# A change to a kernel

A Trainium2 kernel in raw Bass. Each change is traced through the code before it is run; then its result is given, and at the end why.

## The inputs

From the reference program:

~~~python
D_MODEL = 1024
BATCH = 1
SEQ = 1024
DEPTH = 1
DEC_BATCH = 1
DEC_SEQ = 64
PAST_LEN = 512
CHUNK = 64
EPS = 1e-6
GLA_HEADS = 4
GLA_DK = 64
GLA_DV = 128
GLA_RANK = 16
GLA_TAU = 16.0
FOX_HEADS = 8
FOX_DH = 64
MEM_HEADS = 4
MEM_DH = 128
N_MEM = 256
N_BRANCH = 3
BRANCH_W = 512
Q_BLOCK = 128
PEER_HEADS = 8
N_KEYS = 128
N_EXPERTS = N_KEYS * N_KEYS
PEER_TOPK = 16
PEER_DKEY = 256
PEER_DHALF = PEER_DKEY // 2
PEER_TOK_BLOCK = 128
IN_SIZES = (GLA_HEADS * GLA_DK, GLA_HEADS * GLA_DK, GLA_HEADS * GLA_DV, GLA_HEADS * GLA_DV, GLA_RANK,
            FOX_HEADS * FOX_DH, FOX_HEADS * FOX_DH, FOX_HEADS * FOX_DH, FOX_HEADS,
            MEM_HEADS * MEM_DH, N_BRANCH * D_MODEL)
IN_TOTAL = sum(IN_SIZES)
kernel_name = "hybrid_gla_fox_mem_peer_stream_step"
~~~

The reference program's inputs, by name, type and shape:

~~~text
x_prompt: float32 [1, 1024, 1024]
x_sample: float32 [1, 64, 1024]
mem_prompt: float32 [1, 256, 1024]
cache_fox_k: float32 [1, 1, 512, 8, 64]
cache_fox_v: float32 [1, 1, 512, 8, 64]
cache_fox_logf: float32 [1, 1, 512, 8]
state_gla: float32 [1, 1, 4, 64, 128]
cache_mem_k: float32 [1, 1, 256, 4, 128]
cache_mem_v: float32 [1, 1, 256, 4, 128]
g_attn: float32 [1, 1024]
w_in: float32 [1, 1024, 6680]
gla_w_a2: float32 [1, 16, 256]
gla_b_a: float32 [1, 256]
gla_g_out: float32 [1, 128]
fox_b_f: float32 [1, 8]
fox_g_q: float32 [1, 64]
fox_g_k: float32 [1, 64]
mem_g_q: float32 [1, 128]
mem_g_in: float32 [1, 1024]
mem_w_kv: float32 [1, 1024, 1024]
mem_g_k: float32 [1, 128]
w_branch: float32 [1, 3, 512, 1024]
w_out: float32 [1, 1024, 1024]
g_ffn: float32 [1, 1024]
peer_w_q: float32 [1, 1024, 2048]
peer_sub_keys: float32 [1, 8, 2, 128, 128]
peer_u: float32 [1, 16384, 1024]
peer_v: float32 [1, 16384, 1024]
~~~

## The kernel

This version passes the check below. Parts that the changes do not touch are left out, as marked.

~~~python
import concourse.bass as bass
from concourse import mybir
from contextlib import ExitStack
F32 = mybir.dt.float32
U32 = mybir.dt.uint32
I32 = mybir.dt.int32
ALU = mybir.AluOpType
ACT = mybir.ActivationFunctionType
AX = mybir.AxisListType
D = 1024
DT = D // 128
SEQ, SAMPLE_T, PAST = 1024, 64, 512
TOKENS = SEQ + SAMPLE_T
TILES = SEQ // 128
NT = TILES + 1
PAST_TILES = PAST // 128
EPS = 1e-6
CHUNK = 64
GH, GDK, GDV, GRANK = 4, 64, 128, 16
GLA_TAU = 16.0
FH, FD = 8, 64
AD = FD + 2
MH, MD, NMEM = 4, 128, 256
MT = NMEM // 128
BW = 512
BRANCHES = 3
HEADS, TOPK, NK = 8, 16, 128
NEG = -3.0e38
MASKED = -1.0e30
P_COLS = 3608
P_CHUNKS = 8
PW = P_COLS // P_CHUNKS
FV, FF = 2576, 3088
CQ, CK, CV, CG, CA, CFQ, CFK, CFF, CMQ, C_COLS = 0, 256, 512, 1024, 1536, 1552, 2064, 2576, 2584, 3096
AREA = 21504
RING = 8
PAIR = 2
GROUPS = ([0, 1, 2], [3, 4, 5], [6, 7, 8])
GATE_COLS = BRANCHES * DT * 128 + BRANCHES * 4 * 128
PRE_MEM, PRE_STEPS = 6, 6 + 2 * HEADS + 1
def width_of(t):
    return 128 if t < TILES else SAMPLE_T
def rows(t):
    return slice(t * 128, t * 128 + width_of(t))
def first_of(g):
    return GROUPS[g][0]
def tokens_of(g):
    return sum(width_of(t) for t in GROUPS[g])
def past_blocks(t):
    return t if t < TILES else PAST_TILES
def two_rounds(t):
    return past_blocks(t) + 1 > 4
def pairs_of(i):
    return 8 if i < TILES else 4
def pair_index(i, r, q):
    return (i * HEADS + r) * 8 + q if i < TILES else TILES * HEADS * 8 + r * 4 + q
ALL_PAIRS = [(i, r, q) for i in range(NT) for r in range(HEADS) for q in range(pairs_of(i))]
ALL_HEADS = [(i, r) for i in range(NT) for r in range(HEADS)]
def pick_at(i, r, q):
    n = i * HEADS + r
    if i == TILES:
        n += 2
    elif n == TILES * HEADS - 1:
        n += 1 + q // 4
    else:
        n += 1
        if q >= 4:
            return None, None
    return (n, q % 4) if n < len(ALL_HEADS) else (None, None)
def weight_items():
    items, fresh = [], [0]
    for g in range(len(GROUPS)):
        items += [("in", g, k) for k in range(P_CHUNKS)]
        fresh.append(len(items))
        items += [("gate", g, k) for k in range(DT)]
        items += [("out", g, n) for n in range(2)]
        items += [("sco", g, n) for n in range(4)]
    return items, fresh
ITEMS, FRESH = weight_items()
ITEM = {item: k for k, item in enumerate(ITEMS)}
def mixer_steps(t):
    steps = [("mix", t, k) for k in range(8)]
    if two_rounds(t):
        steps.append(("fox", t, 0, 0))
        for k in range(1, FH + 1):
            steps += [("fox", t, k, 0), ("fox", t, k, 1)]
        steps.append(("fox", t, FH + 1, 1))
    else:
        steps += [("fox", t, k, 0) for k in range(FH + 2)]
    return steps + [("mix", t, 8), ("mix", t, 9)]
def front_steps(g):
    n = len(GROUPS[g])
    steps = [(("in_prep", g, p), 3.0) for p in range(n + 1)]
    steps += [(("in_unit", g, k, j), 6.0) for k in range(P_CHUNKS) for j in range(n)]
    for t in GROUPS[g]:
        if t == TILES:
            steps.append((("past", -1, 0), 2.0))
            steps += [(("past", u, k), 2.0) for u in range(PAST_TILES) for k in range(2)]
        steps += [(s, 3.0) for s in mixer_steps(t)]
    steps += [(("gate", g, k, b), 12 * tokens_of(g) / 600.0) for k in range(DT) for b in range(BRANCHES)]
    steps += [(("out", g, p), 7.0) for p in range(2 * n + 1)]
    steps += [(("sco", g, k, j), 7.0) for k in range(4) for j in range(n)]
    return steps
def make_plan():
    front = front_steps(0)
    late = 3 * len(GROUPS[0])
    first, rest = front[:-late], front[-late:]
    plan = [(None, [s]) for s, _ in first]
    for e in range(PRE_STEPS):
        plan[e + 2] = (("pre", e), plan[e + 2][1])
    plan.append((("start",), []))
    for g in range(len(GROUPS)):
        pairs = [("pair", i, r, q) for i in GROUPS[g] for r in range(HEADS) for q in range(pairs_of(i))]
        ahead = (rest if g == 0 else []) + (front_steps(g + 1) if g + 1 < len(GROUPS) else [])
        total = sum(w for _, w in ahead)
        slots = len(pairs) - 2 * pairs_of(GROUPS[g][-1])
        done, k = 0.0, 0
        for n, pair in enumerate(pairs):
            beside = []
            while k < len(ahead) and done + ahead[k][1] / 2 <= total * (n + 1) / slots:
                beside.append(ahead[k][0])
                done += ahead[k][1]
                k += 1
            plan.append((pair, beside))
        assert k == len(ahead)
    plan.append((("end",), []))
    return plan
PLAN = make_plan()
def rows_apart():
    rows = []
    for expert, beside in PLAN:
        if expert and expert[0] == "pair":
            _, i, r, q = expert
            long = any(step[0] in ("in_unit", "gate", "out", "sco") for step in beside)
            two = long and not (r == 0 and q == 0)
            rows.append(() if i >= GROUPS[-1][0] else (0, 1) if two else (1,))
    return rows
APART = rows_apart()
APART_BEFORE = [sum(len(x) for x in APART[:n]) for n in range(len(APART) + 1)]
SUMMED_BEFORE = [sum(len(x) < PAIR for x in APART[:n]) for n in range(len(APART) + 1)]
def apart(n):
    return APART[n]
def apart_before(n):
    return APART_BEFORE[n]
def summed_before(n):
    return SUMMED_BEFORE[n]
class Scope:
    def __init__(self, nc, ctx, tag):
        self.nc, self.ctx, self.tag, self.sems = nc, ctx, tag, []
    def sb(self, name, shape, dt=F32):
        return self.ctx.enter_context(self.nc.sbuf_tensor(f"{self.tag}_{name}", shape, dt))
    def pb(self, name, shape, dt=F32):
        return self.ctx.enter_context(self.nc.psum_tensor(f"{self.tag}_{name}", shape, dt))
    def sem(self, name):
        self.sems.append(self.ctx.enter_context(self.nc.semaphore(f"{self.tag}_{name}")))
        return self.sems[-1]
    def retire(self):
        ids = sorted(x.num for x in self.sems)
        assert ids == list(range(ids[0], ids[-1] + 1))
        with self.nc.Block() as block:
            @block.gpsimd
            def _(pool):
                pool.sem_clear(range(ids[0], ids[-1] + 1))
def constants(nc, c):
    with nc.Block() as block:
        s = c.sem("const")
        @block.gpsimd
        def _(pool):
            n = [0]
            def step(ins):
                n[0] += 1
                ins.then_inc(s, 1)
                pool.wait_ge(s, n[0])
# ... lines 174 to 202 left out
def h3(ap, h):
    return ap.rearrange("p (h d) -> p h d", h=h)
def layer(nc, c, t_in, outs, dram, ctx):
# ... lines 206 to 208 left out
    attT, S, carry = c.attT, c.S, c.carry
    V = sb("V", [128, TILES, BW])
# ... lines 211 to 215 left out
    def flat(at, n, parts=128):
        assert at + n <= AREA
        return c.area[:parts, at:at + n]
    def cube(at, a, b, parts=128):
        return flat(at, a * b, parts).rearrange("p (a b) -> p a b", a=a)
    W_COLS = GATE_COLS
    W = [flat(k * W_COLS, W_COLS) for k in range(2)]
# ... lines 223 to 229 left out
    P = flat(0, C_COLS)
# ... lines 231 to 243 left out
    PT = [cube(A0 + 2048, 8, 128), cube(A0 + 7680, 8, 128)]
# ... lines 245 to 264 left out
    ring = c.ring
# ... lines 266 to 288 left out
    def rcube(at, a, b):
        return rflat[:, at:at + a * b].rearrange("p (a b) -> p a b", a=a)
# ... lines 291 to 297 left out
    def rw_place(r):
        return rw[r // 4 % 2][:, :, r % 4 * NK:(r % 4 + 1) * NK]
# ... lines 300 to 304 left out
    proj, hT_sp, x1, h_sp, sc_sp, rw_sp, kT_sp, mkT_sp = dram
# ... lines 306 to 350 left out
    def units_in(g):
        return 8 * (first_of(g) + len(GROUPS[g]))
    def in_unit(g, k, j):
        return 8 * first_of(g) + k * len(GROUPS[g]) + j
    def sco_unit(g, k, j):
        return 4 * first_of(g) + k * len(GROUPS[g]) + j
    def every(total, ring_size, k):
        return (total - k + ring_size - 1) // ring_size
    def item_used(item):
        kind, g, k = item
        n, t0 = len(GROUPS[g]), first_of(g)
        if kind == "in":
            return s_mm, 8 * t0 + (k + 1) * n
        if kind == "gate":
            return s_gmm, 24 * g + 3 * (k + 1)
        if kind == "out":
            return s_omm, 2 * (t0 + n) - 1 + k
        return s_cmm, 4 * t0 + (k + 1) * n
    def item_ready(item):
        k = ITEM[item]
        return s_w[k % 2], 16 * (k // 2 + 1)
    def k_store(t):
        return s_kTput[t % 2], 16 * (t // 2 + 1)
    def trail(front, experts):
        left = []
        for expert, beside in PLAN:
            if expert and expert[0] in experts:
                experts[expert[0]](*expert[1:])
            for step in left:
                front[step[0]](*step[1:])
            left = []
            for step in beside:
                if step[0] in ("in_unit", "gate", "sco") and expert and expert[0] == "pair":
                    left.append(step)
                elif step[0] in front:
                    for old in left:
                        front[old[0]](*old[1:])
                    left = []
                    front[step[0]](*step[1:])
    def walk(front, experts, front_first):
        for expert, beside in PLAN:
            if not front_first and expert and expert[0] in experts:
                experts[expert[0]](*expert[1:])
            for step in beside:
                if step[0] in front:
                    front[step[0]](*step[1:])
            if front_first and expert and expert[0] in experts:
                experts[expert[0]](*expert[1:])
    @block.sync
    def _(sp):
        def load_item(k):
            item = ITEMS[k]
            kind, g, n = item
            if k >= 2:
                used, value = item_used(ITEMS[k - 2])
                sp.wait_ge(used, value)
            w = W[k % 2]
            if kind == "in":
                sp.dma_start(w[:, 0:DT * PW], t_in["w_in1"][n]).then_inc(s_w[k % 2], 16)
            elif kind == "gate":
                sp.dma_start(w[:, 0:GATE_COLS], t_in["w_gb"][n]).then_inc(s_w[k % 2], 16)
            elif kind == "sco":
                if g == 0 and n == 0:
                    for r in range(2):
                        sp.wait_ge(s_rw[r], 32)
                sp.dma_start(w[:, 0:4096], rw_sp[n]).then_inc(s_w[k % 2], 16)
            else:
                sp.dma_start(w[:, 0:4096].rearrange("p (a b) -> p a b", a=DT),
                             t_in["w_out"][:, n * 512:(n + 1) * 512].rearrange("(a p) n -> p a n", p=128))\
                    .then_inc(s_w[k % 2], 16)
        def open_run(item):
            k = ITEM[item]
            if k in FRESH:
                load_item(k)
                load_item(k + 1)
        def next_item(item):
            k = ITEM[item] + 2
            if k < len(ITEMS) and not (k in FRESH or (k - 1) in FRESH):
                load_item(k)
        def scores_stored(g):
            for k in range(3):
                sp.wait_ge(s_cput[k], 16 * every(4 * (first_of(g) + len(GROUPS[g])), 3, k))
        def load_x(t):
            sp.dma_start(xt[t % 2][:width_of(t), :], t_in["x_all"][rows(t), :]).then_inc(s_x[t % 2], 16)
        def pre_loads():
            sp.dma_start(m_x[:, :, :], t_in["mem"].rearrange("(a p) d -> p a d", p=128)).then_inc(s_pre, 16)
            for n in range(2):
                sp.dma_start(m_w[n][:, :, :], t_in["w_kv"][:, n * 512:(n + 1) * 512].rearrange(
                    "(a p) n -> p a n", p=128)).then_inc(s_pkv, 16)
            for dst, src, n in ((m_g[:, :], t_in["mem_g_in"], D), (m_gk[:, :], t_in["mem_g_k"], MD),
                                (wa2[:, :], t_in["gla_w_a2"][0], None), (ba_bc[:, :], t_in["gla_b_a"], 256),
                                (go_bc[:, :], t_in["gla_g_out"], GDV), (bf_bc[:, :], t_in["fox_b_f"], FH),
                                (gq_bc[:, :], t_in["fox_g_q"], FD), (gk_bc[:, :], t_in["fox_g_k"], FD),
                                (gm_bc[:, :], t_in["mem_g_q"], MD)):
                sp.dma_start(dst, src if n is None else src[0:1, :].broadcast_to([128, n])).then_inc(s_pre, 16)
        def in_prep(g, p):
            t0, n = first_of(g), len(GROUPS[g])
            if p == 0:
                if g:
                    scores_stored(g - 1)
                    for t in GROUPS[g - 1]:
                        sp.wait_ge(s_spill[t % 2], 32 * (t // 2 + 1))
                load_x(t0)
                sp.dma_start(g_bc[:, :], t_in["g_attn"][0:1, :].broadcast_to([128, D])).then_inc(s_gin, 16)
                if n > 1:
                    load_x(t0 + 1)
                open_run(("in", g, 0))
                if g == 0:
                    pre_loads()
            elif p + 1 < n:
                sp.wait_ge(s_h, t0 + p)
                load_x(t0 + p + 1)
            if p == n:
                sp.wait_ge(s_hT, t0 + n)
                N = tokens_of(g)
                sp.dma_start(hT_sp3[:, :, t0 * 128:t0 * 128 + N], hT_in[:, :, 0:N]).then_inc(s_hTput, 16)
        def in_unit_(g, k, j):
            t = GROUPS[g][j]
            u, T = in_unit(g, k, j), width_of(t)
            if j == len(GROUPS[g]) - 1:
                next_item(("in", g, k))
            sp.wait_ge(s_ev[u % 2], u // 2 + 1)
            sp.dma_start(proj[rows(t), k * PW:(k + 1) * PW], p_out[u % 4][:T, :]).then_inc(s_put[u % 4], 16)
        def projected(g):
            sp.wait_ge(s_mm, units_in(g))
            for k in range(4):
                sp.wait_ge(s_put[k], 16 * every(units_in(g), 4, k))
            sp.wait_ge(s_hTput, 16 * (g + 1))
        def load_P(t):
            T = width_of(t)
            sp.dma_start(P[:T, 0:CFF], proj[rows(t), 0:CFF]).then_inc(s_P, 16)
            sp.dma_start(P[:T, CFF:C_COLS], proj[rows(t), FF:P_COLS]).then_inc(s_P, 16)
            slot = t if t < TILES else PAST_TILES
            if t == TILES:
                sp.wait_ge(s_pv, FH * TILES)
                sp.wait_ge(s_vout, 16 * TILES)
            sp.dma_start(V[:T, slot, :], proj[rows(t), FV:FV + BW]).then_inc(s_P, 16)
        def load_keys(t, h):
            n = past_blocks(t)
            if n:
                sp.dma_start(kTs[h % 2][:, 0:n * 128], kT_sp[t // TILES, h, :, 0:n * 128]).then_inc(s_ks[h % 2], 16)
        def keys_stored(t):
            if t == TILES:
                sp.wait_ge(*k_store(TILES + PAST_TILES - 1))
            elif t:
                sp.wait_ge(*k_store(t - 1))
        def mix(t, k):
            T = width_of(t)
            g = next(g for g in range(len(GROUPS)) if t in GROUPS[g])
            if k == 0 and t == first_of(g):
                projected(g)
                load_P(t)
                sp.wait_ge(s_pst, 48)
                sp.dma_start(mkT[:, :, :].rearrange("p h k -> p (h k)"), mkT_sp[:, :]).then_inc(s_mkv, 16)
                sp.dma_start(mv[:, :, :], outs["mem_v"].rearrange("(a p) n -> p a n", p=128)).then_inc(s_mkv, 16)
            if k == 2:
                k_dst, v_dst = (outs["k_p"], outs["v_p"]) if t < TILES else (outs["k_s"], outs["v_s"])
                r = rows(t) if t < TILES else slice(0, T)
                slot = t if t < TILES else PAST_TILES
                sp.wait_ge(s_P, 48 * (t + 1))
                sp.dma_start(v_dst[r, :], V[:T, slot, :]).then_inc(s_vout, 16)
                sp.wait_ge(s_kn, t + 1)
                sp.dma_start(h3(k_dst[r, :], FH), k_aug[:T, :, 0:FD]).then_inc(s_kout, 16)
            if k == 3:
                lf_dst = outs["lf_p"] if t < TILES else outs["lf_s"]
                r = rows(t) if t < TILES else slice(0, T)
                sp.wait_ge(s_ls, t + 1)
                sp.dma_start(lf_dst[r, :], ls[:T, 256:264]).then_inc(s_lfout, 16)
            if k == 4:
                sp.wait_ge(s_trk, t + 1)
                sp.wait_ge(s_kout, 16 * (t + 1))
                keys_stored(t)
                load_keys(t, 0)
                load_keys(t, 1)
                if t < TILES:
                    sp.wait_ge(s_kT, t + 1)
                    done, _ = k_store(t)
                    sp.dma_start(kT_sp[0].rearrange("h r k -> r h k")[:, :, t * 128:(t + 1) * 128], kTt[:, :, :])\
                        .then_inc(done, 16)
            if k == 7 and t + 1 < NT and t + 1 in GROUPS[g]:
                if t + 1 < TILES:
                    sp.wait_ge(s_ogl, t + 1)
                    load_P(t + 1)
            if k == 7 and t == GROUPS[g][-1]:
                sp.wait_ge(s_ogl, t + 1)
                load_item(ITEM["gate", g, 0])
            if k == 9:
                if t == TILES - 1:
                    sp.wait_ge(s_S2, TILES)
                    sp.dma_start(outs["st_p"].rearrange("h d e -> d h e"), S[0][:, :, :]).then_inc(s_sout, 16)
                if t == TILES:
                    sp.wait_ge(s_S1, NT)
                    sp.dma_start(outs["st_s"].rearrange("h d e -> d h e"), S[1][:, :, :]).then_inc(s_sout, 16)
        def fox(t, k, sub):
            if sub == 0 and k + 2 < FH and past_blocks(t):
                sp.wait_ge(s_qk, FH * t + k + 1)
                load_keys(t, k + 2)
        def past(u, k):
            def load(n):
                sp.dma_start(k_aug[:, :, 0:FD], h3(t_in["fox_k"][n * 128:(n + 1) * 128, :], FH)).then_inc(s_ck, 16)
                sp.dma_start(ls[:, 256:264], t_in["fox_logf"][n * 128:(n + 1) * 128, :]).then_inc(s_ck, 16)
            if u < 0:
                sp.wait_ge(s_ofox, TILES)
                sp.wait_ge(s_kout, 16 * TILES)
                sp.wait_ge(s_lfout, 16 * TILES)
                load(0)
                sp.dma_start(mk[:, :, :], t_in["cache_mem_k"].rearrange("(a p) n -> p a n", p=128)).then_inc(s_mem2, 16)
                sp.dma_start(mv[:, :, :], t_in["cache_mem_v"].rearrange("(a p) n -> p a n", p=128)).then_inc(s_mem2, 16)
                sp.wait_ge(s_vout, 16 * TILES)
                sp.dma_start(V[:, 0:PAST_TILES, :], t_in["fox_v"].rearrange("(a p) n -> p a n", p=128))\
                    .then_inc(s_V2, 16)
                load_P(TILES)
                sp.wait_ge(s_sout, 16)
                sp.dma_start(S[0][:, :, :], t_in["state_gla"].rearrange("h d e -> d h e")).then_inc(s_S0, 16)
            elif k == 1:
                if u + 1 < PAST_TILES:
                    sp.wait_ge(s_ptrk, u + 1)
                    load(u + 1)
                sp.wait_ge(s_pkT, u + 1)
                done, _ = k_store(TILES + u)
                sp.dma_start(kT_sp[1].rearrange("h r k -> r h k")[:, :, u * 128:(u + 1) * 128], kTt[:, :, :])\
                    .then_inc(done, 16)
        def gate(g, k, b):
            t0, n, N = first_of(g), len(GROUPS[g]), tokens_of(g)
            if k == 0 and b == 0:
                sp.wait_ge(s_oT, 3 * (t0 + n))
                sp.wait_ge(s_vout, 16 * (t0 + n))
                sp.wait_ge(s_kout, 16 * (t0 + n))
                sp.wait_ge(s_lfout, 16 * (t0 + n))
                last = min(t0 + n - 1, TILES - 1)
                sp.wait_ge(*k_store(last))
                if last:
                    sp.wait_ge(*k_store(last - 1))
                load_item(ITEM["gate", g, 1])
                sp.dma_start(g_hT[:, :, 0:N], hT_sp3[:, :, t0 * 128:t0 * 128 + N]).then_inc(s_hTl, 16)
            if b == BRANCHES - 1:
                next_item(("gate", g, k))
        def out_(g, p):
            t0, n = first_of(g), len(GROUPS[g])
            j, half = p // 2, p % 2
            def load(j):
                t = GROUPS[g][j]
                sp.dma_start(xy[t % 2][:width_of(t), :], t_in["x_all"][rows(t), :]).then_inc(s_xo[t % 2], 16)
            if p == 0:
                sp.wait_ge(s_gmm, 24 * (g + 1))
                sp.wait_ge(s_mix, 8 * (g + 1))
                sp.dma_start(gf_bc[:, :], t_in["g_ffn"][0:1, :].broadcast_to([128, D])).then_inc(s_gf, 16)
                for j in range(min(2, n)):
                    load(j)
            elif half == 1:
                t = GROUPS[g][j]
                T = width_of(t)
                if j == n - 1:
                    next_item(("out", g, 0))
                    next_item(("out", g, 1))
                sp.wait_ge(s_x1, t + 1)
                sp.dma_start(x1[rows(t), :], xy[t % 2][:T, :]).then_inc(s_spill[t % 2], 16)
                sp.wait_ge(s_h2, t + 1)
                sp.dma_start(h_sp[rows(t), :], hn[t % 2][:T, :]).then_inc(s_spill[t % 2], 16)
                if j + 2 < n:
                    sp.wait_ge(s_spill[t % 2], 32 * (t // 2 + 1))
                    load(j + 2)
        def sco_(g, k, j):
            t = GROUPS[g][j]
            T, v = width_of(t), sco_unit(g, k, j)
            if j == len(GROUPS[g]) - 1:
                next_item(("sco", g, k))
            sp.wait_ge(s_cev[v % 2], v // 2 + 1)
            sp.dma_start(sc_sp[rows(t), k * 512:(k + 1) * 512], sco[v % 3][:T, :]).then_inc(s_cput[v % 3], 16)
        def load_sc(n):
            i, r = ALL_HEADS[n]
            g = next(g for g in range(len(GROUPS)) if i in GROUPS[g])
            v = sco_unit(g, r // 2, i - first_of(g))
            sp.wait_ge(s_cput[v % 3], 16 * (v // 3 + 1))
            sp.dma_start(sc[n % 2][:width_of(i), :], sc_sp[rows(i), r * 256:(r + 1) * 256]).then_inc(s_sc[n % 2], 16)
        def load_h(i):
            T = width_of(i)
            if i >= 2:
                sp.wait_ge(s_dot, pair_index(i - 1, 0, 0))
            sp.wait_ge(s_spill[i % 2], 32 * (i // 2 + 1))
            sp.dma_start(h_cur[i % 2][:T, :], h_sp[rows(i), :]).then_inc(s_hcur, 16)
            if i == TILES:
                sp.dma_start(h_cur[i % 2][T:2 * T, :], h_sp[rows(i), :]).then_inc(s_hcur, 16)
        def load_x1(i):
            if i >= 2:
                sp.wait_ge(s_out, 16 * (i - 1))
            sp.wait_ge(s_spill[i % 2], 32 * (i // 2 + 1))
            sp.dma_start(ysb[i % 2][:width_of(i), :], x1[rows(i), :]).then_inc(s_xres, 16)
        def load_wq(r):
            sp.dma_start(wq[r % 3][:, :], t_in["w_qT"][r * 128:(r + 1) * 128, :]).then_inc(s_wq[r % 3], 16)
        def pre(e):
            if e == 5:
                sp.wait_ge(s_pp, 4)
                sp.dma_start(skT[:, :, :], t_in["sub_kT"].rearrange("h c k -> c h k")).then_inc(s_psk, 16)
                for r in range(3):
                    load_wq(r)
            if e == 6:
                sp.wait_ge(s_pe, 4)
                sp.dma_start(outs["mem_k"].rearrange("(a p) n -> p a n", p=128), m_kn[:, :, :]).then_inc(s_pst, 16)
                sp.dma_start(outs["mem_v"].rearrange("(a p) n -> p a n", p=128), m_mv[:, :, :]).then_inc(s_pst, 16)
            if e == 7:
                sp.wait_ge(s_pe, 5)
                sp.dma_start(mkT_sp[:, :], m_mkT[:, :]).then_inc(s_pst, 16)
            r = e - PRE_MEM
            if r >= 1:
                if r + 2 < 16:
                    sp.wait_ge(s_pp, e - 1)
                    load_wq(r + 2)
                if r % 4 == 0:
                    sp.wait_ge(s_pe, e - 1)
                    n = r // 4 - 1
                    sp.dma_start(rw_sp[n], rw[n % 2][:, :, :].rearrange("p a b -> p (a b)")).then_inc(s_rw[n % 2], 16)
        def start():
            load_sc(0)
            load_sc(1)
            load_h(0)
            load_x1(0)
        def store_y(i):
            sp.wait_ge(s_yev, i + 1)
            sp.dma_start(outs["y"][rows(i), :], ysb[i % 2][:width_of(i), :]).then_inc(s_out, 16)
        def pair(i, r, q):
            n = i * HEADS + r
            if q == 0:
                if r == 0 and i:
                    store_y(i - 1)
                if n + 2 < len(ALL_HEADS):
                    sp.wait_ge(s_sfree, n + 1)
                    load_sc(n + 2)
                if r == HEADS - 1 and i + 1 < NT:
                    load_x1(i + 1)
                    load_h(i + 1)
        def end():
            store_y(NT - 1)
            sp.wait_ge(s_out, 16 * NT)
            sp.wait_ge(s_sout, 32)
            sp.wait_ge(s_vout, 16 * NT)
            sp.wait_ge(s_kout, 16 * NT)
            sp.wait_ge(s_lfout, 16 * NT)
# ... lines 689 to 692 left out
    def _(pe):
        mm_ = nc.tensor.matmul
        tr_ = nc.tensor.transpose
        def in_prep(g, p):
            if p == 0:
                return
            j = p - 1
            t = GROUPS[g][j]
            T = width_of(t)
            pe.wait_ge(s_h, t + 1)
            if t:
                pe.wait_ge(s_hT, t)
            for dt in range(DT):
                ins = tr_(PA[:, dt * 128:dt * 128 + T], ht[t % 2][:T, dt * 128:(dt + 1) * 128], c.ident[:T, :T])
            ins.then_inc(s_tr, 1)
        def in_unit_(g, k, j):
            t = GROUPS[g][j]
            T, u = width_of(t), in_unit(g, k, j)
            if j == 0:
                pe.wait_ge(*item_ready(("in", g, k)))
                if k == 0:
                    pe.wait_ge(s_hT, first_of(g) + len(GROUPS[g]))
            if u >= 4:
                pe.wait_ge(s_ev[u % 2], u // 2 - 1)
# ... lines 717 to 721 left out
        def forget_sums(T):
            mm_(PC[:T, 0:FH], c.upto[:T, :T], ls[:T, 256:264], start=True, stop=True)
            return mm_(PC[:, FH:2 * FH], c.ones[:T, :], ls[:T, 256:264], start=True, stop=True)
        def keys_transposed(T):
            for h in range(FH):
                ins = tr_(PB[:AD, h * 128:h * 128 + T], k_aug[:T, h, :], c.ident[:T, :T])
            return ins
        def mix(t, k):
            T = width_of(t)
# ... lines 731 to 834 left out
        def fox(t, k, sub):
# ... lines 836 to 867 left out
            def values(h):
                if h == 0:
                    pe.wait_ge(s_omem, t + 1)
                    if t == TILES:
                        pe.wait_ge(s_V2, 16)
                pe.wait_ge(s_PT[0], FH * t + h + 1)
                if two:
                    pe.wait_ge(s_PT[1], FH * (t - 4) + h + 1)
                for b in range(n + 1):
                    ins = mm_(PC[:T, 512 + h * FD:512 + (h + 1) * FD], PT[h % 2][:widths[b], b, :T],
                              V[:widths[b], b, h * FD:(h + 1) * FD], start=b == 0, stop=b == n)
                ins.then_inc(s_pv, 1)
            if sub == 0:
                if 1 <= k <= FH:
                    transposed(k - 1, 0)
                if k < FH:
                    scores(k)
            if sub == 1 and k <= FH:
                transposed(k - 1, 1)
            if sub == (1 if two else 0) and k >= 2:
                values(k - 2)
        def past(u, k):
# ... lines 890 to 907 left out
        def gate(g, k, b):
# ... lines 909 to 911 left out
            if k == 0:
                if b == 0:
                    pe.wait_ge(s_hTl, 16 * (g + 1))
                pe.wait_ge(s_oT, 3 * (first_of(g) + len(GROUPS[g])))
            if u >= 3:
                pe.wait_ge(s_gm, u - 2)
# ... lines 918 to 925 left out
        def out_(g, p):
            t0, n = first_of(g), len(GROUPS[g])
            j, half = p // 2, p % 2
            if half == 0 and j:
                t = GROUPS[g][j - 1]
                T = width_of(t)
# ... lines 932 to 937 left out
            if j < n:
                t = GROUPS[g][j]
                T = width_of(t)
                if p < 2:
                    pe.wait_ge(s_mix, 8 * (g + 1))
                    pe.wait_ge(*item_ready(("out", g, half)))
                if half == 0 and j >= 2:
                    pe.wait_ge(s_x1, t - 1)
                w = W[ITEM["out", g, half] % 2]
# ... lines 947 to 950 left out
        def sco_(g, k, j):
            t = GROUPS[g][j]
            t0, n = first_of(g), len(GROUPS[g])
            T, v = width_of(t), sco_unit(g, k, j)
            if j == 0:
# ... lines 956 to 999 left out
        def pair(i, r, q):
            n = pair_index(i, r, q)
            T = width_of(i)
            if r == 0 and q == 0 and i:
                pe.wait_ge(s_yev, i)
            rows_here = [k for k in range(PAIR) if k not in apart(n)]
# ... lines 1006 to 1008 left out
            for k in rows_here:
                j = (n * PAIR + k) % RING
                for e in range(2):
                    ins = mm_(p_y[:T, e * 512:(e + 1) * 512], diag[:, j, :T],
                              ring[:, j, D + e * 512:D + (e + 1) * 512],
                              start=r == 0 and q == 0 and k == 0, stop=True, skip_group_check=True)
            ins.then_inc(s_vdone, 1)
        walk({"in_prep": in_prep, "in_unit": in_unit_, "mix": mix, "fox": fox,
              "past": past, "gate": gate, "out": out_, "sco": sco_}, {"pre": pre, "pair": pair}, True)
    @block.scalar
    def _(act):
        n_chain, n_weigh = [0], [0]
        def link(ins):
            n_chain[0] += 1
            ins.then_inc(s_al, 1)
            act.wait_ge(s_al, n_chain[0])
        a_ = nc.scalar.activation
        def in_prep(g, p):
            n = len(GROUPS[g])
            if p < n:
                t = GROUPS[g][p]
                T = width_of(t)
# ... lines 1031 to 1034 left out
            if p:
                t = GROUPS[g][p - 1]
                T = width_of(t)
# ... lines 1038 to 1040 left out
        def in_unit_(g, k, j):
            t = GROUPS[g][j]
            T, u = width_of(t), in_unit(g, k, j)
            if u % 2 == 0:
                act.wait_ge(s_mm, u + 1)
                if u >= 4:
                    act.wait_ge(s_put[u % 4], 16 * (u // 4))
                nc.scalar.copy(p_out[u % 4][:T, :], banks[2 + u % 4][:T, :PW]).then_inc(s_ev[0], 1)
        def mix(t, k):
            T = width_of(t)
            if k == 1:
                act.wait_ge(s_P, 48 * (t + 1))
                a_(sq[:T, :], P[:T, CFQ:CFQ + 2 * BW], ACT.Square).then_inc(s_msqs, 1)
                a_(sqm[:T, :], P[:T, CMQ:CMQ + BW], ACT.Square).then_inc(s_msqs, 1)
                act.wait_ge(s_gam, t + 1)
                nc.scalar.copy(gaT[:, :T], PC[:GRANK, :T]).then_inc(s_gaT, 1)
                act.wait_ge(s_ss, t + 1)
                a_(st[:T, 20:36], st[:T, 0:16], ACT.Sqrt, bias=c.eps[:T, :], scale=1.0 / FD)
                a_(st[:T, 36:40], st[:T, 16:20], ACT.Sqrt, bias=c.eps[:T, :], scale=1.0 / MD).then_inc(s_st, 1)
            if k == 2:
                act.wait_ge(s_z, t + 1)
                link(a_(zb[:T, :], z[:T, :], ACT.Abs))
                link(a_(zb[:T, :], zb[:T, :], ACT.Exp, scale=-1.0))
                a_(zb[:T, :], zb[:T, :], ACT.Ln, bias=c.one[:T, :]).then_inc(s_zb, 1)
            if k == 3:
                act.wait_ge(s_trm, t + 1)
                nc.scalar.copy(mqT[:, :, :T], h3(PB[:, 0:512], MH)[:, :, :T]).then_inc(s_mqT, 1)
                act.wait_ge(s_cum, t + 1)
                a_(eb[:T, 0, :], PA[:T, 0:256], ACT.Exp)
                a_(eb[:T, 1, :], PA[:T, 0:256], ACT.Exp, scale=-1.0)
                a_(eb[:T, 2, :], PA[:T, 256:512], ACT.Exp)
                a_(ebl[:, :], PA[:GDK, 512:520], ACT.Exp).then_inc(s_eb, 1)
            if k == 4:
                act.wait_ge(s_trq, t + 1)
                nc.scalar.copy(qT[:, :, :T], h3(PA[:AD, :], FH)[:, :, :T]).then_inc(s_qT, 1)
                act.wait_ge(s_mmax, t + 1)
                for h in range(MH):
                    ins = a_(pm[:T, h, :], PC[:T, h * NMEM:(h + 1) * NMEM], ACT.Exp, bias=mstat[:T, h:h + 1],
                             accum_out=mstat[:T, MH + h:MH + h + 1])
                ins.then_inc(s_pm, 1)
            if k == 5:
                act.wait_ge(s_trg, t + 1)
                nc.scalar.copy(qkdT[:, :, :T], h3(PA[:GDK, :], 2 * GH)[:, :, :T]).then_inc(s_gT, 1)
                act.wait_ge(s_trp, t + 1)
                nc.scalar.copy(pmT[:, :, :T], h3(PB[:, :], MH * MT)[:, :, :T]).then_inc(s_pmT, 1)
                a_(sig[:T, :], P[:T, CG:CG + BW], ACT.Sigmoid).then_inc(s_msqs, 1)
            if k == 7:
                act.wait_ge(s_og, t + 1)
                a_(sqm[:T, :], PC[:T, 0:512], ACT.Square).then_inc(s_gsq, 1)
                act.wait_ge(s_gss, t + 1)
                a_(st[:T, 44:48], st[:T, 40:44], ACT.Sqrt, bias=c.eps[:T, :], scale=1.0 / GDV).then_inc(s_gst, 1)
            if k in (8, 9):
                for n, b in (((0, 0), (1, 2)) if k == 8 else ((2, 1),)):
                    act.wait_ge(s_tro, 3 * t + n + 1)
                    src = PB[:, 0:512] if b == 1 else PA[:, n * 512:(n + 1) * 512]
                    at = (t - first_of(next(g for g in range(len(GROUPS)) if t in GROUPS[g]))) * 128
                    nc.scalar.copy(g_oT[:, 4 * b:4 * b + 4, at:at + T], h3(src, 4)[:, :, :T]).then_inc(s_oT, 1)
        def fox(t, k, sub):
# ... lines 1099 to 1111 left out
        def past(u, k):
            if u < 0:
                act.wait_ge(s_mkm2, 1)
                nc.scalar.copy(mkT[:, :, :].rearrange("p h k -> p (h k)"), PA[:, :]).then_inc(s_mkT2, 1)
        def gate(g, k, b):
            N, u = tokens_of(g), 24 * g + 3 * k + b
            act.wait_ge(s_gmm, u + 1)
            if u >= 2:
                act.wait_ge(s_gm, u - 1)
            a_(sg[u % 2][:, 0:N], (PA, PB, PC)[u % 3][:, 0:N], ACT.Sigmoid).then_inc(s_sg, 1)
        def out_(g, p):
            n = len(GROUPS[g])
            j, half = p // 2, p % 2
            if half == 0 and j:
                t = GROUPS[g][j - 1]
                T = width_of(t)
# ... lines 1128 to 1130 left out
            if half == 1:
                t = GROUPS[g][j]
                T = width_of(t)
# ... lines 1134 to 1141 left out
        def sco_(g, k, j):
            t = GROUPS[g][j]
            T, v = width_of(t), sco_unit(g, k, j)
            if v % 2 == 0:
                act.wait_ge(s_cmm, v + 1)
                if v >= 3:
                    act.wait_ge(s_cput[v % 3], 16 * (v // 3))
                nc.scalar.copy(sco[v % 3][:T, :], banks[v % 4][:T, :]).then_inc(s_cev[0], 1)
        def soften(n):
            T = width_of(ALL_HEADS[n][0])
            act.wait_ge(s_top, n + 1)
            a_(ex[:T, :], top[:T, :], ACT.Exp, bias=smx[:T, 0:1], accum_out=smx[:T, 1:2]).then_inc(s_ex, 1)
# ... lines 1154 to 1172 left out
        def pre(e):
# ... lines 1174 to 1197 left out
            r = e - PRE_MEM - 1
            if r >= 0 and r % 2 == 0:
                act.wait_ge(s_pp, e - 1)
                if r >= 8:
                    act.wait_ge(s_rw[r // 4 % 2], 16)
                nc.scalar.copy(rw_place(r), h3(p_y[:, :], DT)).then_inc(s_pe, 1)
        def start():
            soften(0)
        def pair(i, r, q):
            n = i * HEADS + r
            if q == 0:
                act.wait_ge(s_idx, n + 1)
                if i == TILES:
                    link(nc.scalar.copy(gw[SAMPLE_T:128, n % 3, 0:8], gw[0:SAMPLE_T, n % 3, 8:16]))
            weigh(i, r, q)
            head, piece = pick_at(i, r, q)
            if piece == 2:
                soften(head)
# ... lines 1216 to 1218 left out
    def _(dve):
        n_chain, n_pick = [0], [0]
        def link(ins):
            n_chain[0] += 1
            ins.then_inc(s_dl, 1)
            dve.wait_ge(s_dl, n_chain[0])
        def linked(ins):
            n_pick[0] += 1
            ins.then_inc(s_de, 1)
            dve.wait_ge(s_de, n_pick[0])
        tt = nc.vector.tensor_tensor
        def in_prep(g, p):
            n = len(GROUPS[g])
            if p < n:
                t = GROUPS[g][p]
                T = width_of(t)
# ... lines 1235 to 1243 left out
        def in_unit_(g, k, j):
            t = GROUPS[g][j]
            T, u = width_of(t), in_unit(g, k, j)
            if u % 2:
                dve.wait_ge(s_mm, u + 1)
                if u >= 4:
                    dve.wait_ge(s_put[u % 4], 16 * (u // 4))
                nc.vector.tensor_copy(p_out[u % 4][:T, :], banks[2 + u % 4][:T, :PW]).then_inc(s_ev[1], 1)
        def sums_added(T):
            link(tt(out=cs[:T, :], in0=PC[:T, 0:FH], in1=carry[:T, :], op=ALU.add))
            nc.vector.tensor_copy(q_aug[:T, :, FD + 1], cs[:T, :])
            nc.vector.tensor_scalar(out=k_aug[:T, :, FD], in0=cs[:T, :], scalar1=-1.0, scalar2=None, op0=ALU.mult)
            return tt(out=carry[:, :], in0=PC[:, FH:2 * FH], in1=carry[:, :], op=ALU.add)
        def mix(t, k):
            T = width_of(t)
            chunks = 2 if t < TILES else 1
            def bc(col, h, d):
                return st[:T, col:col + h].unsqueeze(2).broadcast_to([T, h, d])
            def scaled(out, src, col, gain, heads, d):
                link(tt(out=out, in0=h3(src, heads), in1=bc(col, heads, d), op=ALU.mult))
                return tt(out=out, in0=out,
                          in1=gain[:T, :].unsqueeze(1).broadcast_to([T, heads, d]), op=ALU.mult)
# ... lines 1266 to 1364 left out
        def fox(t, k, sub):
            T, n, two = width_of(t), past_blocks(t), two_rounds(t)
            if sub == 0 and k < FH:
                ps = (PB, PA)[k % 2]
                dve.wait_ge(s_qk, FH * t + k + 1)
                own = ps[:T, n * 128:n * 128 + T]
                link(tt(out=own, in0=own, in1=c.causal[:T, :T], op=ALU.add))
                nc.vector.tensor_reduce(out=fmax[:T, k:k + 1], in_=ps[:T, 0:n * 128 + T], axis=AX.X, op=ALU.max,
                                        negate=True).then_inc(s_max, 1)
            if sub == 1 and k <= FH:
                h = k - 1
                dve.wait_ge(s_trh[1], FH * (t - 4) + h + 1)
# ... lines 1377 to 1392 left out
        def gate(g, k, b):
            N, u = tokens_of(g), 24 * g + 3 * k + b
            dve.wait_ge(s_sg, u + 1)
            to = acc if b == 0 else part
            tt(out=to[:, 0:N], in0=sg[u % 2][:, 0:N], in1=(PA, PB, PC)[u % 3][:, 512:512 + N], op=ALU.mult)\
                .then_inc(s_gm, 1)
            dve.wait_ge(s_gm, u + 1)
            if b == 1:
                link(tt(out=acc[:, 0:N], in0=acc[:, 0:N], in1=part[:, 0:N], op=ALU.add))
            if b == 2:
                tt(out=mixT[:, k, 0:N], in0=acc[:, 0:N], in1=part[:, 0:N], op=ALU.add).then_inc(s_mix, 1)
                dve.wait_ge(s_mix, 8 * g + k + 1)
        def out_(g, p):
            n = len(GROUPS[g])
            j, half = p // 2, p % 2
            if half == 1:
                t = GROUPS[g][j]
                T = width_of(t)
# ... lines 1411 to 1421 left out
        def sco_(g, k, j):
            t = GROUPS[g][j]
            T, v = width_of(t), sco_unit(g, k, j)
            if v % 2:
                dve.wait_ge(s_cmm, v + 1)
                if v >= 3:
                    dve.wait_ge(s_cput[v % 3], 16 * (v // 3))
                nc.vector.tensor_copy(sco[v % 3][:T, :], banks[v % 4][:T, :]).then_inc(s_cev[1], 1)
        def best_of_side(n, p):
            T = width_of(ALL_HEADS[n][0])
            if p == 0:
                dve.wait_ge(s_sc[n % 2], 16 * (n // 2 + 1))
            s, rep = sc[n % 2][:T, p * NK:(p + 1) * NK], sc_rep[:T, p * NK:(p + 1) * NK]
            lo, hi = v16[:T, p, 0:8], v16[:T, p, 8:16]
            linked(nc.vector.max(lo, s))
            nc.vector.max_index(i16[:T, p, 0:8], lo, s)
            linked(nc.vector.match_replace(rep, lo, s, NEG))
            linked(nc.vector.max(hi, rep))
            linked(nc.vector.max_index(i16[:T, p, 8:16], hi, rep))
        def best_sums_first(n):
            T = width_of(ALL_HEADS[n][0])
            nc.vector.tensor_copy(i16f[:T, :, :], i16[:T, :, :])
            tt(out=cand[:T, :].rearrange("p (a b) -> p a b", b=TOPK),
               in0=v16[:T, 0, :].unsqueeze(2).broadcast_to([T, TOPK, TOPK]),
               in1=v16[:T, 1, :].unsqueeze(1).broadcast_to([T, TOPK, TOPK]), op=ALU.add).then_inc(s_sfree, 1)
            dve.wait_ge(s_sfree, n + 1)
            linked(nc.vector.max(top[:T, 0:8], cand[:T, :]))
            nc.vector.tensor_scalar(out=smx[:T, 0:1], in0=top[:T, 0:1], scalar1=-1.0, scalar2=None, op0=ALU.mult)
            nc.vector.max_index(pos[:T, 0:8], top[:T, 0:8], cand[:T, :])
            linked(nc.vector.match_replace(cand_rep[:T, :], top[:T, 0:8], cand[:T, :], NEG))
        def best_sums_second(n):
            T = width_of(ALL_HEADS[n][0])
            nc.vector.max(top[:T, 8:16], cand_rep[:T, :]).then_inc(s_top, 1)
            dve.wait_ge(s_top, n + 1)
            linked(nc.vector.max_index(pos[:T, 8:16], top[:T, 8:16], cand_rep[:T, :]))
            nc.vector.tensor_single_scalar(posab[:T, 0, :], pos[:T, :], 4, ALU.logical_shift_right)
            linked(nc.vector.tensor_single_scalar(posab[:T, 1, :], pos[:T, :], 15, ALU.bitwise_and))
            linked(nc.vector.tensor_copy(posabf[:T, :, :], posab[:T, :, :]))
        def expert_numbers(n):
            T = width_of(ALL_HEADS[n][0])
            oh = onehot[:T, :, :, :].rearrange("p s k a -> p (s k) a")
            linked(tt(out=oh, in0=c.iota16[:T, :].unsqueeze(1).broadcast_to([T, 32, 16]),
                      in1=posabf[:T, :, :].rearrange("p s k -> p (s k)").unsqueeze(2).broadcast_to([T, 32, 16]),
                      op=ALU.is_equal))
            linked(tt(out=onehot[:T, :, :, :], in0=onehot[:T, :, :, :],
                      in1=i16f[:T, :, :].unsqueeze(2).broadcast_to([T, 2, TOPK, TOPK]), op=ALU.mult))
            linked(nc.vector.tensor_reduce(out=isel[:T, :, :].rearrange("p s k -> p (s k)"), in_=oh, axis=AX.X,
                                           op=ALU.add))
        def softmax_weights(n):
            i, r = ALL_HEADS[n]
            T = width_of(i)
            if n >= 3:
                dve.wait_ge(s_diag, pair_index(*ALL_HEADS[n - 2], 0))
            nc.vector.scalar_tensor_tensor(out=idx[:T, n % 3, :], in0=isel[:T, 0, :], scalar=float(NK),
                                           in1=isel[:T, 1, :], op0=ALU.mult, op1=ALU.add)
            dve.wait_ge(s_ex, n + 1)
            linked(nc.vector.reciprocal(smx[:T, 2:3], smx[:T, 1:2]))
            nc.vector.tensor_scalar(out=gw[:T, n % 3, :], in0=ex[:T, :], scalar1=smx[:T, 2:3], scalar2=None,
                                    op0=ALU.mult).then_inc(s_idx, 1)
        def dot(i, r, q):
            n = pair_index(i, r, q)
            if r == 0 and q == 0:
                dve.wait_ge(s_hcur, 16 * (i + 1 if i < TILES else TILES + 2))
            for k in range(PAIR):
                j, turn = (n * PAIR + k) % RING, (n * PAIR + k) // RING
                dve.wait_ge(s_slot[j], 16 * (turn + 1))
                ins = nc.vector.tensor_tensor_reduce(
                    out=ring[:, j, 0:D], in0=ring[:, j, 0:D], in1=h_cur[i % 2][:, :], scale=1.0, scalar=0.0, op0=ALU.mult,
                    op1=ALU.add, accum_out=dots[:, q * PAIR + k:q * PAIR + k + 1])
            ins.then_inc(s_dot, 1)
# ... lines 1492 to 1504 left out
        def finish(i):
            T = width_of(i)
            r, q = HEADS - 1, pairs_of(i) - 1
            dve.wait_ge(s_vdone, summed_before(pair_index(i, r, q) + 1))
            dve.wait_ge(s_xres, 16 * (i + 1))
            if apart(pair_index(i, r, q)):
                dve.wait_ge(s_vapart, apart_before(pair_index(i, r, q) + 1))
            y = ysb[i % 2]
            tt(out=y[:T, :], in0=p_y[:T, :], in1=y[:T, :], op=ALU.add).then_inc(s_yev, 1)
        def pick(n, piece):
            if piece == 0:
                best_of_side(n, 0)
                best_of_side(n, 1)
            elif piece == 1:
                best_sums_first(n)
            elif piece == 2:
                best_sums_second(n)
            elif piece == 3:
                expert_numbers(n)
                softmax_weights(n)
        def pre(e):
# ... lines 1526 to 1552 left out
            r = e - PRE_MEM - 1
            if r >= 0 and r % 2:
                dve.wait_ge(s_pp, e - 1)
                if r >= 8:
                    dve.wait_ge(s_rw[r // 4 % 2], 16)
                nc.vector.tensor_copy(rw_place(r), h3(p_y[:, :], DT)).then_inc(s_pe, 1)
        def start():
            for piece in range(4):
                pick(0, piece)
        def pair(i, r, q):
            dot(i, r, q)
            values(pair_index(i, r, q) - 1)
            if r == 0 and q == 0 and i:
                finish(i - 1)
            pick(*pick_at(i, r, q))
        def end():
            finish(NT - 1)
# ... lines 1570 to 1572 left out
    def _(pool):
# ... lines 1574 to 1595 left out
        LEAD = RING // PAIR - 1
        def start():
            for n in range(LEAD):
                gather(n)
        def pair(i, r, q):
            n = pair_index(i, r, q) + LEAD
            if n < len(ALL_PAIRS):
                gather(n)
        walk({}, {"start": start, "pair": pair}, False)
def program(nc, t, out):
    with ExitStack() as ctx:
# ... lines 1607 to 1615 left out
        c.S = [c.sb(f"S{k}", [GDK, GH, GDV]) for k in range(2)]
# ... lines 1617 to 1620 left out
        c.ring = c.sb("ring", [128, RING, 2 * D])
        c.PA, c.PB, c.PC, c.p_y = (c.pb(n, [128, 1024]) for n in ("PA", "PB", "PC", "p_y"))
        dram = [nc.dram_tensor(n, shape, F32, kind="Internal").ap() for n, shape in (
# ... lines 1624 to 1627 left out
def kernel(x_prompt, x_sample, mem_prompt, cache_fox_k, cache_fox_v, cache_fox_logf, state_gla,
# ... lines 1629 to 1663 left out
    t = {k: nc.dram_tensor(f"in_{k}", v.shape, F32, kind="ExternalInput").ap() for k, v in laid.items()}
    out = {k: nc.dram_tensor(f"out_{k}", v, F32, kind="ExternalOutput").ap() for k, v in shapes.items()}
# ... lines 1666 to 1675 left out
~~~

## The check

Each version is built for the chip and then run in the instruction-level simulator with its race detector on. The run must end, and the outputs must be finite and agree with the reference within bounds. A version can fail by a data race, a semaphore race, a deadlock, NaN or inf, wrong values, a read of memory that it has not written, or a refusal by the build. The simulator fills memory that was never written with NaN and refuses most reads of bytes that still belong to an earlier tile. The race detector takes semaphore waits and drains, with what follows from them, as order. Queue order serves between TensorE's matmuls and transposes, except in the row-tile case below; on another engine it does not order a compute instruction's write after an earlier compute instruction's read, whatever the distance. It also counts as data races, when nothing orders them, two engines on one PSUM bank and 32-partition quadrant, reads included; two matmuls from different row tiles of one tiling mode into one bank and quadrant; and two Pool instructions in which different Q7 cores both read or both write the same 16 partitions, the cores being counted from each operand's start partition. A wait on an engine's compute instruction covers its earlier compute instructions. Most reads of SBUF or PSUM bytes last written under another tensor's name are refused, padding included.

## Change 1, to the kernel above

~~~diff
--- before.py
+++ after.py
@@ -35,7 +35,7 @@
 AREA = 21504
 RING = 8
 PAIR = 2
-GROUPS = ([0, 1, 2], [3, 4, 5], [6, 7, 8])
+GROUPS = ([0, 1], [2, 3, 4], [5, 6, 7], [8])
 GATE_COLS = BRANCHES * DT * 128 + BRANCHES * 4 * 128
 PRE_MEM, PRE_STEPS = 6, 6 + 2 * HEADS + 1
 def width_of(t):
~~~

### Trace

1. The single hunk changes `GROUPS` from three groups of three tiles to [0,1], [2,3,4], [5,6,7], [8]. It alters `first_of`, `tokens_of`, `ITEMS`, `FRESH`, `PLAN`, `APART`, unit numbers on `s_mm`/`s_ev`/`s_put`, the `W` slots, and the place of tile 8 in its group. No tensor shape is edited.

2. Weight items. Each group adds 8+8+2+4 = 22 items, and `fresh` becomes [0, 8, 30, 52, 74]. Slot `W[k % 2]` keeps its parity because 22 is even. Does the "in" run of a later group still get loaded? Item 22 is not in `FRESH`, so `next_item(("sco", 0, 2))` loads 22 and `("sco", 0, 3)` loads 23. `item_used` for "in" gives 8*t0+(k+1)*n: group 3, k=0 gives 64+1 = 65, the count after unit 64. That is consistent.

3. Units. Group 0 has units 0 to 15, group 1 has 16 to 39, group 2 has 40 to 63, group 3 has 64 to 71. PE waits `s_ev[u % 2]` for u//2-1, which is the evacuation of unit u-4. At u=64 the value is 31, and unit 60 brings parity 0 to 31. The ring of four banks and four `p_out` slots keeps working.

4. Plan for group 0. The front has 3+16+40+24+5+8 = 96 steps, `late` is 6, and 90 remain. `pre` steps occupy plan entries 2 to 24. Mixing begins at entry 19, so `pre(17)` to `pre(22)` now run beside `mix(0, 0..5)`; formerly entries up to 27 were projection. Does this collide? The printed late `pre` code evacuates `p_y`, while the printed mix code uses PA, PB and PC; rw is written through `rw_place`. On SP, `mix(0,0)` waits `s_pst` for 48, issued by `pre(6)` and `pre(7)`, well before. Full buffer placement is in left-out lines, so this place carries no finding.

5. `APART`. The test `i >= GROUPS[-1][0]` moves from 6 to 8, so tiles 6 and 7 now have rows apart. `finish` counts with `summed_before` and `apart_before`, which follow the same table. The consumers of the apart rows are partly left out; no finding.

6. Group 3 with n=1. `in_prep(3,0)` loads tile 8 only, and `in_prep(3,1)` waits `s_hT` for 9 and stores hT. Then come eight `in_unit` steps, then `past(-1,0)`, the eight past steps, then `mix(8,0)`. In the former grouping tile 8 followed tiles 6 and 7, whose `mix(6,0)` had called `projected(2)`.

7. Is `load_P(TILES)` in `past(-1,0)` now ordered after the projection stores? Its explicit waits on SP are `s_ofox` TILES, `s_kout`, `s_lfout` and `s_vout` at 16*TILES, then in `load_P` `s_pv` and `s_vout`. All concern tiles 0 to 7. The call `projected(g)` sits only in `mix(t,0)` with `t == first_of(g)`, which for tile 8 comes later. Before `past`, `in_unit_(3,7,0)` waits `s_ev[1]` for 36 and issues the store of `proj[rows(8), 7*451:8*451]` with `s_put[3]`. No wait for that increment stands between it and `sp.dma_start(P[:T, CFF:C_COLS], proj[rows(t), FF:P_COLS])`, which reads columns 3088 to 3608. The stores of units 68 to 71 have no later unit whose evacuation would wait for them.

8. Could the common SP queue order them? The Trainium skill's DMA page says that two DMAs on one engine or queue are not ordered for a read after a write; only the completion semaphore is. So the write of `proj` and the read of the same bytes are unordered: a DRAM data race on every schedule.

9. Then `mix(8,0)` has `t == first_of(3)`: `projected(3)`, a second `load_P(8)` into P, and `mkT`/`mv` reloaded from `mkT_sp` and `outs["mem_v"]`. On `s_P`, the readers of P and V wait for the count that the first load brings, not for the second P and V writes. `mv` from `cache_mem_v` was also issued in `past(-1,0)`, and no wait on `s_mem2` is printed on SP before the second write. `s_P` would receive 96 for tile 8 against a wait of 48*9 = 432, so the first load alone meets it and it does not cover the second. The sample's memory keys and values could also be replaced by the prompt's.

10. Weighing: weights, units and plan counts close. Tile 8 as first of its group makes the early `load_P(8)` race with projection stores, met before the double loads, the doubled `s_P` count and the wrong memory values. No printed wait cycle stops the run earlier. The forecast is a data race on `proj`, with further races on P, V and `mv` behind it.

Verdict before the run: it fails with a data race (chance of passing: 2 in 100).

### Result

The version failed with a data race.

~~~text
RaceCondition: Single-core race (core 0)
READ(proj) without proper synchronization with prior op WRITE(proj) that updates l_put1 to 288, but this READ only waited on l_put1 >= 272. Both are SDMA packets (numbered per (queue, engine) ring, over the whole run, in the order their producers registered them): prior is packets on HWDGE queue of SP (qSPDynamicHW) engines 0,1,2,3,4,5,6,7,8,9,10,11,12,13,14,15 (#439 on engine 0); current is packets on HWDGE queue of SP (qSPDynamicHW) engines 0,1,2,3,4,5,6,7,8,9,10,11,12,13,14,15 (#449 on engine 0): same ring (engine 0), but no packet from #439 up to (not including) #449 carries DMB, and a bit [cut]
Prior Instruction I-1058 :  SP DMACopy wait:S[l_ev1]>=35 out=[dt.float32@proj_set+3696847:[[3608, 64], [1, 451]]] in=[dt.float32@c_area_set+17859:[[21504, 64], [1, 451]]] queue=qSPDynamicHW mode=Copy oob_is_err=True cce_op=AluOpType.bypass single_packet=False ant_dge_precooked=False  update:S[l_put1]+=16
Current Instruction I-1078 :  SP DMACopy out=[dt.float32@c_area_set:[[21504, 64], [1, 2576]]] in=[dt.float32@proj_set+3694592:[[3608, 64], [1, 2576]]] queue=qSPDynamicHW mode=Copy oob_is_err=True cce_op=AluOpType.bypass single_packet=False ant_dge_precooked=False  update:S[l_P]+=16
~~~

## Trying a fix

Steps 7 and 8 found it: unit 69 stores columns 2255 to 2705, bringing `l_put1` to 288; `load_P(TILES)` reads 0 to 2575 having waited only for 272. Repair: run the past behind tile 7, then load P, `mkT` and `mv` once after `projected(3)`, curing step 9 too.

~~~diff
--- before.py
+++ after.py
@@ -94,8 +94,8 @@
     steps += [(("in_unit", g, k, j), 6.0) for k in range(P_CHUNKS) for j in range(n)]
     for t in GROUPS[g]:
-        if t == TILES:
+        steps += [(s, 3.0) for s in mixer_steps(t)]
+        if t == TILES - 1:
             steps.append((("past", -1, 0), 2.0))
             steps += [(("past", u, k), 2.0) for u in range(PAST_TILES) for k in range(2)]
-        steps += [(s, 3.0) for s in mixer_steps(t)]
     steps += [(("gate", g, k, b), 12 * tokens_of(g) / 600.0) for k in range(DT) for b in range(BRANCHES)]
     steps += [(("out", g, p), 7.0) for p in range(2 * n + 1)]
@@ -500,8 +500,11 @@
             if k == 0 and t == first_of(g):
                 projected(g)
+                sp.wait_ge(s_pst, 48 if t < TILES else 64)
+                sp.dma_start(mkT[:, :, :].rearrange("p h k -> p (h k)"), mkT_sp[:, :]).then_inc(s_mkv, 16)
+                mv_src = outs["mem_v"] if t < TILES else t_in["cache_mem_v"]
+                sp.dma_start(mv[:, :, :], mv_src.rearrange("(a p) n -> p a n", p=128)).then_inc(s_mkv, 16)
+                if t == TILES:
+                    sp.wait_ge(s_mkv, 32 * (g + 1))
                 load_P(t)
-                sp.wait_ge(s_pst, 48)
-                sp.dma_start(mkT[:, :, :].rearrange("p h k -> p (h k)"), mkT_sp[:, :]).then_inc(s_mkv, 16)
-                sp.dma_start(mv[:, :, :], outs["mem_v"].rearrange("(a p) n -> p a n", p=128)).then_inc(s_mkv, 16)
             if k == 2:
                 k_dst, v_dst = (outs["k_p"], outs["v_p"]) if t < TILES else (outs["k_s"], outs["v_s"])
@@ -532,5 +535,5 @@
                     sp.wait_ge(s_ogl, t + 1)
                     load_P(t + 1)
-            if k == 7 and t == GROUPS[g][-1]:
+            if k == 7 and t == GROUPS[g][-1] and t != TILES - 1:
                 sp.wait_ge(s_ogl, t + 1)
                 load_item(ITEM["gate", g, 0])
@@ -560,5 +563,4 @@
                 sp.dma_start(V[:, 0:PAST_TILES, :], t_in["fox_v"].rearrange("(a p) n -> p a n", p=128))\
                     .then_inc(s_V2, 16)
-                load_P(TILES)
                 sp.wait_ge(s_sout, 16)
                 sp.dma_start(S[0][:, :, :], t_in["state_gla"].rearrange("h d e -> d h e")).then_inc(s_S0, 16)
@@ -571,4 +573,16 @@
                 sp.dma_start(kT_sp[1].rearrange("h r k -> r h k")[:, :, u * 128:(u + 1) * 128], kTt[:, :, :])\
                     .then_inc(done, 16)
+                if u == PAST_TILES - 1:
+                    g = next(g for g in range(len(GROUPS)) if TILES - 1 in GROUPS[g])
+                    sp.wait_ge(s_mem2, 32)
+                    sp.wait_ge(s_mkT2, 1)
+                    sp.wait_ge(s_mkv, 32 * (g + 1))
+                    sp.dma_start(mkT_sp[:, :], mkT[:, :, :].rearrange("p h k -> p (h k)")).then_inc(s_pst, 16)
+                    sp.wait_ge(s_pst, 64)
+                    sp.wait_ge(*k_store(TILES + u - 1))
+                    sp.wait_ge(*k_store(TILES + u))
+                    sp.wait_ge(s_V2, 16)
+                    sp.wait_ge(s_ogl, TILES)
+                    load_item(ITEM["gate", g, 0])
         def gate(g, k, b):
             t0, n, N = first_of(g), len(GROUPS[g]), tokens_of(g)
~~~

P is now read only after every projection store has landed, and each tile adds 48 to `s_P` once. The sample's transposed memory keys survive group 2's gate through `mkT_sp`; the first gate weights wait until the past has left the area. The risk lies in left-out lines: waits of other engines around the past, constants set only under some tile condition, and row bookkeeping for tiles 6 and 7. Passing is a little likelier than failing. Chance of passing: 57 in 100.

The patched version passed the check.

The pass confirms that loading after `projected(3)` ends the race; no chip ran it. The patch cures the fault. `mv` is not loaded only "once": `past(-1,0)` still loads it, now uselessly. Deferring the gate weights rests on left-out placements and gives up their early load; no run tested that hunk alone. With tile 8 behind tile 7 in one group, its P would never be loaded.

## Why change 1 failed

By the Trainium skill's DMA page, a DMA's read is not ordered after an earlier DMA's write by sharing a queue; a wait for the write's full completion count orders it. The message reports such a pair on one ring, with that wait missing. Before the change, `mix(6,0)` called `projected(2)`, with `units_in(2)` = 72, which covered tile 8's stores ahead of `past`. A chip could therefore read stale `proj` bytes. The double loading is a second harm by the code, not run.

The trace in hindsight. The forecast was right. Steps 7 and 8 decided it. Step 7 quoted the copy of columns 3088 to 3608 against unit 71, a pair that also lacks a wait; the message names the earlier copy, columns 0 to 2576, against unit 69, which step 7's remark on units 68 to 71 covers. The plan count of step 4 (96, 6, 90, entries 19 and 24) and the unit and item counts of steps 2 and 3 recount correctly. The failing run did not reach step 9's second fault. In the patched version `past(-1,0)` no longer loads P, and `mix(8,0)` takes the sample's memory keys and values. Steps 4 and 5 rested partly on left-out lines, and the failing run settles neither; the patched version keeps the new `GROUPS`, so the check found no fault at either place.

To carry over. When a regrouping makes a special tile the first of its group, check that every wait tied to `first_of(g)` still comes before that tile's first access to what the wait guards, and that the first-of-group branch does not repeat loads made elsewhere.
